# A change to a kernel

A Trainium2 kernel in Tile for eight cores. Each change is traced through the code before it is run; then its result is given, and at the end why.

## The inputs

From the reference program:

~~~python
D_MODEL = 1024
BATCH = 1
SEQ = 512
DEPTH = 1
RWKV_WIDTH = 512
HEAD_DIM = 64
N_HEADS = RWKV_WIDTH // HEAD_DIM
CONV_WIDTH = D_MODEL - RWKV_WIDTH
CONV_KERNEL = 31
CONV_PAD = CONV_KERNEL // 2
DECAY_LORA = 64
ICLR_LORA = 64
GATE_LORA = 160
N_DIR = 2
D_FF = 2816
LN_EPS = 1e-5
GN_EPS = 64e-5
NORM_EPS = 1e-12
DEEPNORM_ALPHA = (2.0 * DEPTH) ** 0.25
DEEPNORM_BETA = (8.0 * DEPTH) ** -0.25
SHIFT_COLS = 3 * RWKV_WIDTH + N_DIR * DECAY_LORA + N_DIR * ICLR_LORA + GATE_LORA
IN_COLS = SHIFT_COLS + 2 * CONV_WIDTH
RWKV_SPLITS = (RWKV_WIDTH, 2 * RWKV_WIDTH, 3 * RWKV_WIDTH,
               3 * RWKV_WIDTH + N_DIR * DECAY_LORA,
               3 * RWKV_WIDTH + N_DIR * DECAY_LORA + N_DIR * ICLR_LORA)
kernel_name = "hybrid_rwkv7_conformer_conv_deepnorm_encoder"
~~~

The reference program's inputs, by name, type and shape, before any split over the cores:

~~~text
x: bfloat16 [1, 512, 1024]
ffn1_w_in: bfloat16 [1, 1024, 5632]
ffn1_w_out: bfloat16 [1, 2816, 1024]
w_in: bfloat16 [1, 1024, 2976]
mu_prev: bfloat16 [1, 1952]
mu_next: bfloat16 [1, 1952]
w0: bfloat16 [1, 2, 512]
w2: bfloat16 [1, 2, 64, 512]
a0: bfloat16 [1, 2, 512]
a2: bfloat16 [1, 2, 64, 512]
g2: bfloat16 [1, 160, 512]
k_k: bfloat16 [1, 512]
k_a: bfloat16 [1, 512]
r_k: bfloat16 [1, 8, 64]
lnx_g: bfloat16 [1, 512]
lnx_b: bfloat16 [1, 512]
conv_dw: bfloat16 [1, 31, 512]
conv_b: bfloat16 [1, 512]
conv_ln_g: bfloat16 [1, 512]
conv_ln_b: bfloat16 [1, 512]
w_out: bfloat16 [1, 1024, 1024]
ffn2_w_in: bfloat16 [1, 1024, 5632]
ffn2_w_out: bfloat16 [1, 2816, 1024]
ln1_g: bfloat16 [1, 1024]
ln1_b: bfloat16 [1, 1024]
ln2_g: bfloat16 [1, 1024]
ln2_b: bfloat16 [1, 1024]
ln3_g: bfloat16 [1, 1024]
ln3_b: bfloat16 [1, 1024]
~~~

## The kernel

This version passes the check below. Parts that the changes do not touch are left out, as marked.

~~~python
import math
import concourse.bass as bass
from concourse import mybir, masks
F32 = mybir.dt.float32
BF = mybir.dt.bfloat16
I32 = mybir.dt.int32
ACT = mybir.ActivationFunctionType
OP = mybir.AluOpType
GROUP = [list(range(8))]
CORES = ("core_a", "core_b", "hbm")
ALPHA = 2.0 ** 0.25
S = math.exp(-0.5)
# ... lines 13 to 30 left out
class Kernel:
    def __init__(self, tc, ins, outs, pool, psum):
        self.tc, self.nc, self.ins, self.outs = tc, tc.nc, ins, outs
        self.pool, self.psum = pool, psum
        self.n = 0
    def sb(self, shape, dtype=BF, name=None, tag=None, bufs=1):
        self.n += 1
        name = (name or "t") + "_%d" % self.n
        if tag:
            return self.pool.tile(shape, dtype, name=name, tag=tag, bufs=bufs)
        return self.pool.tile(shape, dtype, name=name)
    def ps(self, shape, dtype=F32, tag="g", bufs=4):
        self.n += 1
        return self.psum.tile(shape, dtype, name="%s_%d" % (self.lab, self.n), tag=tag, bufs=bufs)
    lab = "p"
    wps = None
    def warm(self, n, cols=512):
        if self.wps is None:
            self.wps = self.psum.tile([128, 512], F32, name="warm", tag="warm", bufs=1)
        for _ in range(n):
            self.mm(self.wps[:, 0:cols], self.ident[:], self.ident[:].unsqueeze(1).broadcast_to([128, cols // 128, 128]))
    def mm(self, out, lhsT, rhs, start=True, stop=True, check=True):
        return self.nc.tensor.matmul(out, lhsT, rhs, start=start, stop=stop, skip_group_check=not check)
    def evac(self, eng, out, in_):
        if eng == "v":
            return self.nc.vector.tensor_copy(out, in_)
        return self.nc.scalar.copy(out, in_)
    def consts(self):
# ... lines 59 to 62 left out
        self.it = self.sb([128, 2, 64], I32, "iota")
        g.iota(self.it[:, 0, :], pattern=[[1, 64]], base=0, channel_multiplier=0)
        g.iota(self.it[:, 1, :], pattern=[[0, 64]], base=0, channel_multiplier=1)
        self.half = self.sb([128, 128], BF, "half")
        v.tensor_scalar(self.half[:], self.ident[:], 0.5, None, OP.mult)
        self.ones = self.sb([128, 128], BF, "ones")
        v.memset(self.ones[:], 1.0 / 1024.0)
        self.E = self.sb([128, 2, 64], BF, "E")
# ... lines 71 to 76 stand in the diff
        for t, c in ((self.bd1, 1.0), (self.bd64, 1.0 / 64.0), (self.bd512, 1.0 / 512.0)):
            v.memset(t[:], 0.0)
            v.memset(t[0:64, 0:64], c)
            v.memset(t[64:128, 64:128], c)
        self.onerow = self.sb([1, 128], BF, "onerow")
        v.memset(self.onerow[:], 1.0)
    def wkv_consts(self):
        v = self.nc.vector
        t, p = self.it[:, 0, :], self.it[:, 1, :]
        x = self.sb([128, 2, 64], I32, "xor")
        v.tensor_scalar(p, p, 63, None, OP.bitwise_and)
        v.tensor_tensor(x[:, 0, :], t, p, OP.bitwise_xor)
        v.tensor_tensor(x[:, 1, :], t, p, OP.subtract)
        tri = {}
        for nm, op in (("up_s", OP.is_gt), ("up_i", OP.is_ge), ("lo_s", OP.is_lt), ("lo_i", OP.is_le)):
            tri[nm] = self.sb([128, 64], BF, nm)
            v.tensor_scalar(tri[nm][:], x[:, 1, :], 0, None, op)
        self.tri = ((tri["up_i"], tri["up_s"], tri["lo_s"]), (tri["lo_i"], tri["lo_s"], tri["up_s"]))
        self.mpos, self.mneg = self.sb([128, 2, 64], BF, "mpos"), self.sb([128, 2, 64], BF, "mneg")
        self.mrev = self.sb([128, 64], BF, "mrev")
        for sl, a, i, b in ((slice(0, 64), "up_s", "up_i", "lo_s"), (slice(64, 128), "lo_s", "lo_i", "up_s")):
            v.tensor_copy(self.mpos[sl, 0, :], tri[a][sl])
            v.tensor_copy(self.mpos[sl, 1, :], tri[i][sl])
            v.tensor_scalar(self.mrev[sl], tri[b][sl], -1.0, None, OP.mult)
        v.tensor_scalar(self.mneg[:], self.mpos[:], -1.0, None, OP.mult)
        self.lvl = []
        for l in range(6):
            off = self.sb([128, 64], BF, "off%d" % l)
            xs = self.sb([128, 64], I32, "xsh", tag="xsh", bufs=2)
            v.tensor_scalar(xs[:], x[:, 0, :], l, None, OP.arith_shift_right)
            v.tensor_scalar(off[:], xs[:], 1, None, OP.is_equal)
            self.lvl.append(off)
        self.m2 = self.sb([128, 64], BF, "m2")
        v.tensor_tensor(self.m2[:], self.lvl[0][:], self.mrev[:], OP.mult)
# ... lines 111 to 127 left out
    def load_params(self):
        nc, ins, pid = self.nc, self.ins, self.pid
        P = self.sb([128, 128], BF, "P")
        nc.vector.memset(P[:], 0.0)
        row = [0]
        self.row = {}
# ... lines 134 to 141 left out
        for nm in ("ln1_g", "ln1_b"):
# ... lines 143 to 145 left out
        for nm, src in (("mpl", "mu_prev"), ("mnl", "mu_next")):
# ... lines 147 to 149 left out
        for nm in ("k_k", "k_a", "lnx_g", "lnx_b", "conv_b"):
# ... lines 151 to 155 left out
        for nm in ("conv_ln_g", "conv_ln_b"):
            put(nm, dup(ins[nm][0].rearrange("(m c) -> m c", c=64)), 8)
        for nm in ("ln2_g", "ln2_b", "ln3_g", "ln3_b"):
# ... lines 159 to 163 left out
    def load_params_dyn(self):
        r = self.row["mp_r"]
        for i, nm in enumerate(("mu_prev", "mu_next")):
            src = self.ins[nm][0, bass.ds(self.pid * 64, 1088)].rearrange("(j c) -> j c", c=64)[0:17:8]
# ... lines 168 to 174 left out
        self.prm = self.sb([128, 128], F32, "prm")
        nc.vector.tensor_copy(self.prm[:], pt[:, 0:128])
    def col(self, name, i=0, sl=slice(0, 128)):
        r = self.row[name] + i
        return self.prm[sl, r:r + 1]
    def derived(self):
# ... lines 181 to 194 left out
        cl = self.sb([128, 4], F32, "cl")
# ... lines 196 to 231 left out
    def load_mixer(self):
        nc, ins, pid = self.nc, self.ins, self.pid
# ... lines 234 to 246 left out
        for d in range(2):
            sl = slice(64 * d, 64 * d + 64)
            nc.gpsimd.dma_start(out=self.w2bd[sl, sl], in_=ins["w2"][0, d])
# ... lines 250 to 254 left out
    def after(self, dma, anchor):
        self.tc.add_manual_dep(dma.ins, anchor.ins.name,
                               mybir.DependencyInfo(mybir.DependencyClass.Sync, mybir.DependencyReason.DATA), reason="pace")
    def load_wout(self, anchor):
        self.wo = self.sb([128, 16, 1024], BF, "wo")
        src = self.ins["w_out"][0].rearrange("(r c) f -> c r f", c=64)
        for t in (1, 0):
            for h in range(2):
                for q in range(2):
                    r0 = t * 8 + q * 4
                    d = self.nc.sync.dma_start(out=self.wo[64 * h:64 * h + 64, r0:r0 + 4, :], in_=src[:, r0:r0 + 4, :])
                    self.after(d, anchor)
    def up_tile_bank(self):
        self.lab = "up"
        return self.ps([128, 2, 256], F32, tag="up", bufs=3)
    def up_mm(self, bank, w, j, k, xk):
        for g in range(2):
            self.mm(bank[0:HID[j], g, :], w[:, k, g, 128 * j:128 * j + HID[j]], xk,
                    start=(k == 0 and g == 0), stop=(k == 7 and g == 1), check=False)
    def swiglu(self, bank, hT, j):
        n = HID[j]
# ... lines 276 to 282 stand in the diff
            for i in range(2):
                m = 2 * m2 + i
# ... lines 285 to 291 stand in the diff
        with tc.collective(replica_groups=GROUP, shared_outs=[d for d, _, _ in pairs], sems=len(pairs)) as cc:
            incs = [cc.remote_dma_broadcast_einops(d, s, remote_sem=sem, **kw) for (d, s, kw), sem in zip(pairs, cc.sems)]
            for (d, _, _), sem, inc in zip(pairs, cc.sems, incs):
                cc.wait_inc(sem, inc, acquire=[d])
    def a2a(self, recv, send):
        self.bcast([(recv, send, dict(rearrange="R p S f -> S p R f"))])
    def sum8(self, recv):
        self.lab = "sum"
        z = self.ps([128, 256])
        for r in range(8):
            self.mm(z[:], self.half[:], recv[:, r, :], start=(r == 0), stop=(r == 7))
        return z
    def residual(self, zps, xo, n):
        v = self.nc.vector
        zz = self.sb([128, 8, 2, n], BF, "zz", tag="zz%d" % n, bufs=1 + (n == 32))
        v.scalar_tensor_tensor(zz[:, :, 0, :], xo, ALPHA, zps, OP.mult, OP.add)
        v.tensor_tensor(zz[:, :, 1, :], zz[:, :, 0, :], zz[:, :, 0, :], OP.mult)
        return zz
    def stats(self, zz, n):
        self.lab = "st"
        st = self.ps([128, 2, n])
        for m in range(8):
            self.mm(st[:], self.ones[:], zz[:, m], start=(m == 0), stop=(m == 7))
        return st
    def rstd(self, st, n, eps):
        v, s = self.nc.vector, self.nc.scalar
        var = self.sb([128, n], F32, "var", tag="var%d" % n, bufs=2)
        s.activation(var[:], st[:, 0, :], ACT.Square)
        v.tensor_tensor(var[:], st[:, 1, :], var[:], OP.subtract)
        v.tensor_scalar(var[:], var[:], 0.0, eps, OP.max, OP.add)
        s.activation(var[:], var[:], ACT.Ln)
        s.activation(var[:], var[:], ACT.Exp, scale=-0.5)
        return var
    def newton(self, var, n, parts=128, floor=1e-12):
        v = self.nc.vector
        if parts == 128:
# ... lines 328 to 347 stand in the diff
        v = self.nc.vector
        rs = self.rstd(st, n, 1e-5)
        zc = self.sb([128, 8, n], BF, "zc", tag="zc%d" % n, bufs=1 + (n == 32))
        v.tensor_tensor(zc[:], zz[:, :, 0, :], st[:, 0, :].unsqueeze(1).broadcast_to([128, 8, n]), OP.subtract)
        G, B = gains
        for f in range(0, n, 32):
            v.tensor_tensor(zc[:, :, f:f + 32], zc[:, :, f:f + 32], G[:], OP.mult)
        v.tensor_tensor(zc[:], zc[:], rs[:].unsqueeze(1).broadcast_to([128, 8, n]), OP.mult)
        for i, f in enumerate(range(0, n, 32)):
            v.tensor_tensor(out[i], zc[:, :, f:f + 32], B[:], OP.add)
    def run(self):
        tc = self.tc
        E = mybir.EngineType
        with tc.manual_schedule(engines={E.PE, E.Activation, E.DVE, E.SP}):
            self.body()
    def body(self):
        nc, ins, tc = self.nc, self.ins, self.tc
        x = ins["x"][0]
        self.xs = xs = self.sb([128, 4, 1024], BF, "x", tag="x")
        xq = lambda q: nc.sync.dma_start(out=xs[:, :, 256 * q:256 * q + 256],
# ... lines 368 to 379 stand in the diff
        w1, d1 = next(ld)
        xo_tok = self.sb([128, 8, 4, 32], BF, "xo_tok", tag="lall", bufs=2)[0:64].rearrange("p a b c -> p (a b c)")
        for h in range(2):
            nc.sync.dma_start(out=xo_tok[32 * h:32 * h + 32, :], in_=x[bass.ds(self.pid * 32 + 256 * h, 32), :])
        self.load_params_dyn()
        self.load_mixer()
# ... lines 386 to 401 stand in the diff
            self.swiglu(banks[j], h0, j)
        def up1(j, xk, w, h):
            b = self.up_tile_bank()
            for k in range(8):
                self.up_mm(b, w, j, k, xk(k))
            self.swiglu(b, h, j)
        x1k = lambda k: xT[1][:, k, :]
        up1(0, x1k, w1, h1)
# ... lines 410 to 424 stand in the diff
        nc.scalar.copy(x_own[:].rearrange("p m h f -> p (m h f)"), tp[:, 0:512])
        self.x1 = [self.sb([128, 8, 32], BF, "x1") for _ in range(2)]
        self.x1a = [self.sb([128, 8, 8, 32], BF, "x1a", tag="xa", bufs=2) for _ in range(2)]
        lraw = [self.sb([128, 4, 32], BF, "lraw") for _ in range(2)]
        lall = [self.sb([128, 8, 4, 32], BF, "lall", tag="lall", bufs=2) for _ in range(2)]
        rep = dict(repeat="R p f -> S p R f")
        fl3 = lambda t: t[:].rearrange("p r m f -> p r (m f)")
        fl2 = lambda t: t[:].rearrange("p m f -> p (m f)")
        def ln1_head(h):
            z = self.sum8(recv[h])
            return self.residual(z[:].rearrange("p (m f) -> p m f", m=8), x_own[:, :, h, :], 32)
        def ln1_tail(h, zz):
            st = self.stats(zz, 32)
            self.norm(zz, st, 32, self.gains[1], [self.x1[h][:]])
        def ln1_lora(h):
            lp = self.ps([128, 4, 32])
            for j, n in enumerate((128, 128, 128, 32)):
                for k in range(8):
                    self.mm(lp[0:n, j, :], self.wl[:, k, 128 * j:128 * j + n], self.x1[h][:, k, :], start=(k == 0), stop=(k == 7))
            nc.vector.tensor_copy(lraw[h][:, 0:3, :], lp[:, 0:3, :])
            nc.vector.tensor_copy(lraw[h][0:32, 3, :], lp[0:32, 3, :])
            return [(fl3(self.x1a[h]), fl2(self.x1[h]), rep), (fl3(lall[h]), fl2(lraw[h]), rep)]
        nc.gpsimd.memset(lraw[0][:, 3, :], 0.0)
        nc.gpsimd.memset(lraw[1][:, 3, :], 0.0)
# ... lines 449 to 494 stand in the diff
        w2, d2 = r
        def filler():
            self.project(1, (4,))
# ... lines 498 to 505 stand in the diff
            yield from wa
# ... lines 507 to 513 stand in the diff
                    live.remove(q)
            if next(fl, 0) == 0:
# ... lines 516 to 540 stand in the diff
        xk = [lambda k, h=h: x2a[h][:, :, k, :] for h in range(2)]
        fin = [self.sb([128, 256], BF, "fin") for _ in range(2)]
        fina = [self.sb([128, 8, 256], BF, "fina", tag="xT", bufs=2) for _ in range(2)]
        for j in range(3):
            up1(j, xk[0], w2, hh[0])
# ... lines 546 to 554 stand in the diff
        def ln3_norm(h, zz):
            st = self.stats(zz, 32)
            y = self.sb([128, 8, 32], BF, "y3")
            self.norm(zz, st, 32, self.gains[3], [y[:]])
            return y
        def ln3_out(h, y):
            tp = self.ps([128, 1024], BF)
# ... lines 562 to 567 left out
        def store(h):
            o = self.outs[0][0]
            for a in range(4):
# ... lines 571 to 584 stand in the diff
        self.warm(8)
        self.bcast([ln3_out(1, y)])
        store(1)
    th = None
    def mixer_buffers(self):
        g = self.nc.gpsimd
        self.raw = [self.sb([128, 516], BF, "raw") for _ in range(3)]
# ... lines 592 to 600 left out
    def project(self, h, js):
        self.lab = "pj"
        nc = self.nc
        if 4 in js:
            self.th = self.sb([128, 256], BF, "th")
        th = self.th
        for j in js:
            p = self.ps([128, 256])
            for k in range(8):
                self.anchor = self.mm(p[:], self.wm[:, k, j, :, :].rearrange("p a c -> p (a c)"), self.x1a[h][:, :, k, :],
                                      start=(k == 0), stop=(k == 7))
            o = 256 * h
            if j == 4:
                nc.scalar.activation(th[:], p[:], ACT.Tanh, scale=0.5)
            elif j == 3:
                nc.vector.scalar_tensor_tensor(self.u[0:64, o + 15:o + 271], th[0:64], 1.0, p[0:64], OP.add, OP.mult)
                nc.vector.scalar_tensor_tensor(self.u[64:128, o + 14:o + 270], th[64:128], 1.0, p[64:128], OP.add, OP.mult)
            else:
                nc.vector.tensor_copy(self.raw[j][0:64, o + 1:o + 257], p[0:64])
                nc.scalar.copy(self.raw[j][64:128, o + 2:o + 258], p[64:128])
# ... lines 621 to 624 left out
    def shift(self, j):
        p = self.ps([128, 512])
# ... lines 627 to 629 left out
    def lshift(self, j, n, mats):
        p = self.ps([128, 512])
# ... lines 632 to 634 left out
    def chunk_tiles(self):
        sb = self.sb
        self.GR = ((0, 192), (192, 512))
        self.SUB = ((0, 1, 2), (3, 4, 5), (6, 7))
        self.vt = [sb([128, len(ns), 64], BF, "vt") for ns in self.SUB]
        self.XS = [sb([128, 64], BF, "XS") for _ in range(8)]
# ... lines 641 to 644 left out
        self.vb = [sb([128, b - a], BF, "vb") for a, b in self.GR]
        self.vfull = sb([128, 256], BF, "vfull")
        self.gate = sb([128, 256], BF, "gate")
        self.bon = sb([128, 256], F32, "bon")
        self.ab, self.ak, self.MX, self.GT, self.H, self.R = ([None] * 8 for _ in range(6))
    def prep(self, gi):
        nc = self.nc
        v, s, g = nc.vector, nc.scalar, nc.gpsimd
        D = (slice(0, 64), slice(64, 128))
        sb = self.sb
        c0, c1 = self.GR[gi]
        w = c1 - c0
        nch = w // 64
        T = lambda name, dt=BF: sb([128, 320], dt, name, tag="p_" + name)[:, 0:w]
        TT = lambda o, a_, b_: v.tensor_tensor(o, a_, b_, OP.mult)
        def lsh(j, n, mats):
            p = self.ps([128, w])
            for i, off in enumerate((1, 0, 2)):
                self.mm(p[0:n], mats[0:n, i, :], self.lora[0:n, j, off + c0:off + c1], start=(i == 0), stop=(i == 2))
            return p
        def sh(j):
            p = self.ps([128, w])
# ... lines 667 to 670 left out
        wd = T("wd")
        s.activation(wd, p[:], ACT.Tanh)
        yield
        sig = sb([64, nch, 128], BF, "sig")
        for i0 in range(0, nch, 4):
            n = min(4, nch - i0)
            lw = self.ps([64, n, 128])
            for i in range(n):
                self.mm(lw[:, i, :], wd[:, 64 * (i0 + i):64 * (i0 + i) + 64], self.w2bd[:], start=True, stop=False)
                self.mm(lw[:, i, :], self.onerow[:, 0:64], self.w0row[:], start=False, stop=True)
            s.activation(sig[:, i0:i0 + n, :], lw[:], ACT.Tanh, scale=0.5)
        v.tensor_scalar(sig[:], sig[:], 0.5, 0.5, OP.mult, OP.add)
        yield
        kp = sh(1)
        sq, kraw, kb = T("sq"), T("kraw"), T("kb")
        s.activation(sq, kp[:], ACT.Square, scale=self.nkk[:])
        v.tensor_scalar(kraw, kp[:], self.nkk[:], None, OP.mult)
        v.tensor_copy(kb, kp[:])
        yield
        ex = [self.ps([128, w]) for _ in range(3)]
# ... lines 691 to 709 left out
        ath = T("ath")
# ... lines 711 to 714 left out
        nkk, nka, a, ka, kd = (T(n) for n in ("nkk", "nka", "a", "ka", "kd"))
# ... lines 716 to 722 left out
        rb = T("rb")
        s.copy(rb, rp[:])
        vp = sh(2)
        vb = self.vb[gi]
# ... lines 727 to 729 left out
        be, kap, beh, kah = (T(n) for n in ("be", "kap", "beh", "kah"))
# ... lines 731 to 736 left out
        g.tensor_tensor(self.rkd[:, c0:c1], rb, kd, OP.mult)
        self.grp = dict(ar=ar, be=be, kap=kap, beh=beh, kah=kah, e_in=e_in, vb=vb, c0=c0)
        if gi == 0:
            g.tensor_copy(self.vfull[0:64, 0:192], vb[0:64, :])
        else:
            g.tensor_copy(self.vfull[0:64, 192:256], vb[0:64, 0:64])
            g.tensor_copy(self.vfull[64:128, :], vb[64:128, 64:320])
    def gates(self):
        self.lab = "gate"
        nc = self.nc
        v, s = nc.vector, nc.scalar
        D = (slice(0, 64), slice(64, 128))
        gd = self.sb([128, 8, 256], BF, "gd", tag="xT", bufs=2)[:].rearrange("p a b -> p (a b)")[:, 0:1024].rearrange("p (a b) -> p a b", a=2)
        for half, (j, n) in enumerate(((2, 128), (3, 32))):
            p = self.ps([128, 512])
            for i, off in enumerate((1, 0, 2)):
                self.mm(p[0:n], self.dl[j][0:n, i, :], self.lora[0:n, j, off:off + 512], start=(i == 0), stop=(i == 2))
            s.activation(gd[0:n, half, :], p[0:n], ACT.Tanh, scale=0.5)
            v.tensor_scalar(gd[0:n, half, :], gd[0:n, half, :], 1.0, None, OP.add)
        yield
        gp = self.ps([128, 256])
# ... lines 758 to 760 left out
        s.copy(self.gate[:], gp[:])
        yield
    def bonus(self):
        self.lab = "bon"
        nc = self.nc
        v = nc.vector
        D = (slice(0, 64), slice(64, 128))
        bp = self.ps([128, 256])
        for h in range(2):
# ... lines 770 to 775 stand in the diff
        s = self.nc.scalar
        D = (slice(0, 64), slice(64, 128))
        cp = self.ps([128, 256], tag="up", bufs=3)
        for j0 in range(0, 16, 4):
            for j in range(j0, j0 + 4):
                for h in range(2):
                    self.mm(cp[D[h]], self.dwd[:, j, :], self.u[:, 256 * h + 2 * j:256 * h + 2 * j + 256], start=(j == 0), stop=(j == 15))
            yield
        csend, self.crecv = self.sb([128, 256], BF, "csend"), self.sb([128, 8, 32], BF, "crecv")
        s.activation(csend[:], cp[:], ACT.Identity, bias=self.col("conv_b"))
        self.a2a(self.crecv[:], csend[:].rearrange("p (s f) -> p s f", f=32))
        yield
    def wkv(self, si, gr, e0, e1):
        nc = self.nc
        v, s, g = nc.vector, nc.scalar, nc.gpsimd
        D = (slice(0, 64), slice(64, 128))
        sb = self.sb
        ns = self.SUB[si]
        N = len(ns)
        ar = gr["ar"]
        o = ns[0] - gr["c0"] // 64
        ch = lambda t, d, i: t[D[d], 64 * (o + i):64 * (o + i) + 64]
        E0 = self.E[:, 0, :]
        bN = lambda t: t.unsqueeze(1).broadcast_to([128, N, 64])
        bufs = dict(M=2, MT=2, T=2, lt=5)
        def t64(name):
            if name in bufs:
                return sb([128, 3, 64], BF, name, tag="%s_%d" % (name, si % 2), bufs=bufs[name])[:, 0:N]
            return sb([128, N, 64], BF, name)[:]
        pairs = [(i, d) for i in range(N) for d in range(2)]
        ab, ak = sb([128, N, 2, 64], BF, "ab"), sb([128, N, 2, 64], BF, "ak")
        f2 = lambda ap: ap.rearrange("p a t -> p (a t)")
        for dst, src, msk in ((ab, gr["be"], self.mneg), (ak, gr["kap"], self.mpos)):
            p = self.ps([128, N, 128])
            for i, d in pairs:
                self.mm(p[D[d], i, :], ch(src, d, i), f2(ar[D[d], o + i]))
            v.tensor_tensor(dst[:].rearrange("p n a t -> p n (a t)"), p[:],
                            f2(msk[:]).unsqueeze(1).broadcast_to([128, N, 128]), OP.mult)
            if dst is ab:
                p = self.ps([128, N, 64])
                for i, d in pairs:
                    self.mm(p[D[d], i, :], ar[D[d], o + i, 0, :], ch(gr["be"], d, i))
                M, MT = t64("M"), t64("MT")
                v.tensor_tensor(M, p[:], bN(self.m2[:]), OP.mult)
                v.tensor_tensor(M, M, bN(E0), OP.add)
                LT = ab[:, :, 0, :]
                v.tensor_tensor(MT, LT, bN(self.lvl[0][:]), OP.mult)
                v.tensor_tensor(MT, MT, bN(E0), OP.add)
                lt = [None] + [t64("lt") for _ in range(5)]
                for l in range(1, 6):
                    (v if l == 1 else g).tensor_tensor(lt[l], LT, bN(self.lvl[l][:]), OP.mult)
# ... lines 827 to 833 stand in the diff
        def side():
            for dst, src, idn in todo:
                p = self.ps([128, N, 64])
                for i, d in pairs:
                    self.mm(p[D[d], i, :], src(i, d), idn[D[d]])
                s.copy(dst, p[:])
                yield
            p = self.ps([128, N, 64])
            for i, d in pairs:
                self.mm(p[D[d], i, :], ak[D[d], i, 0, :], vt[D[d], i, :])
            s.copy(X[:, :, 1, :], p[:])
            yield
        sd = side()
        for l in range(1, 6):
            Tm = t64("T")
            p = self.ps([128, N, 64])
            for i, d in pairs:
                self.mm(p[D[d], i, :], lt[l][D[d], i, :], M[D[d], i, :])
            self.evac(e0, Tm, p[:])
            next(sd, None)
            yield
            if l < 5:
                p = self.ps([128, N, 64])
# ... lines 857 to 859 left out
                v.tensor_tensor(M2, p[:], M, OP.add)
                M = M2
            pt = self.ps([128, N, 64])
            for i, d in pairs:
                self.mm(pt[D[d], i, :], Tm[D[d], i, :], MT[D[d], i, :], start=True, stop=False)
                self.mm(pt[D[d], i, :], E0[D[d]], MT[D[d], i, :], start=False, stop=True)
# ... lines 866 to 869 left out
        for _ in sd:
# ... lines 871 to 888 left out
        for i, d in pairs:
            self.mm(p[D[d], i, :], bt[D[d], i, :], MX[D[d], i, 1, :], start=True, stop=False)
            self.mm(p[D[d], i, :], kt[D[d], i, :], vt[D[d], i, :], start=False, stop=True)
        s.copy(H, p[:])
        p = self.ps([128, N, 64])
        for i, d in pairs:
            self.mm(p[D[d], i, :], MX[D[d], i, 0, :], ab[D[d], i, 1, :])
        v.tensor_tensor(R, p[:], ar[:, o:o + N, 1, :], OP.add)
# ... lines 897 to 899 left out
        yield
    def step(self, d, n, to):
        self.lab = "stp"
        sl = (slice(0, 64), slice(64, 128))[d]
        p = self.ps([128, 64], tag=("up", "g")[d], bufs=(3, 4)[d])
        self.mm(p[sl], self.E[sl, 0, :], self.H[n][sl], start=True, stop=False)
        self.mm(p[sl], self.GT[n][sl], self.XS[n][sl], start=False, stop=True)
        self.evac("va"[d], self.XS[to][sl], p[sl])
    def rwkv_out(self, cl):
# ... lines 909 to 911 left out
        D = (slice(0, 64), slice(64, 128))
        sb = self.sb
        Y = self.ps([128, 4, 64], tag="up", bufs=3)
        for i in range(7):
# ... lines 916 to 918 left out
            if i == 0:
                for n in range(8):
                    o = Y[D[n // 4], n % 4, :]
                    vt = [self.vt[k][:, n - ns[0], :] for k, ns in enumerate(self.SUB) if n in ns][0]
                    self.mm(o, self.MX[n], self.ab[n], start=(n % 4 == 0), stop=False, check=False)
# ... lines 924 to 959 stand in the diff
        v, s = nc.vector, nc.scalar
        sb = self.sb
        crecv = self.crecv
# ... lines 963 to 980 stand in the diff
        D = (slice(0, 64), slice(64, 128))
        if t == 1:
            self.mix = [self.ps([128, 8, 32], tag="up", bufs=3) for _ in range(2)]
        for m in range(8):
            for r in range(8):
                for h in range(2):
                    first = t == 1 and m == 0 and r == 0
                    last = t == 0 and m == 7 and r == 7
                    self.mm(self.mix[h][:, m, :], self.wo[D[h], 8 * t + r, 128 * m:128 * m + 128], src[D[h], r, :],
                            start=first, stop=last, check=False)
def kernel(tc, ins, outs):
    with tc.sbuf_pool(name="sbuf", bufs=1) as pool, tc.psum_pool(name="psum", bufs=1) as psum:
        Kernel(tc, ins, outs, pool, psum).run()
~~~

## The check

Each version is built for the chip and then run in the instruction-level simulator with its race detector on. The run must end, and the outputs must be finite and agree with the reference within bounds. A version can fail by a data race, a semaphore race, a deadlock, NaN or inf, wrong values, a read of memory that it has not written, or a refusal by the build. The simulator fills memory that was never written with NaN and refuses most reads of bytes that still belong to an earlier tile. Tile gives a tile its slot at its first write; tiles of one tag take their slots in the order in which the code first writes them, while other ready work may be reordered; a deadlock over slots is found when the kernel is built. The race detector takes semaphore waits and drains, with what follows from them, as order. Queue order serves between TensorE's matmuls and transposes, except in the row-tile case below; on another engine it does not order a compute instruction's write after an earlier compute instruction's read, whatever the distance. It also counts as data races, when nothing orders them, two engines on one PSUM bank and 32-partition quadrant, reads included; two matmuls from different row tiles of one tiling mode into one bank and quadrant; and two Pool instructions in which different Q7 cores both read or both write the same 16 partitions, the cores being counted from each operand's start partition. A wait on an engine's compute instruction covers its earlier compute instructions. Most reads of SBUF or PSUM bytes last written under another tensor's name are refused, padding included.

## Change 1, to the kernel above

~~~diff
--- before.py
+++ after.py
@@ -71,6 +71,8 @@
         v.tensor_tensor(
             self.E[:], self.ident[:, 0:64].unsqueeze(1).broadcast_to([128, 2, 64]),
             self.ident[:, 64:128].unsqueeze(1).broadcast_to([128, 2, 64]), OP.add)
+        self.cen = self.sb([128, 64], BF, "cen")
+        v.tensor_scalar(self.cen[:], self.E[:, 0, :], -1.0 / 64.0, None, OP.add)
         self.nE = self.sb([128, 64], BF, "nE")
         v.tensor_scalar(self.nE[:], self.E[:, 0, :], -1.0, None, OP.mult)
         self.bd1, self.bd64, self.bd512 = (self.sb([128, 128], BF, n) for n in ("bd1", "bd64", "bd512"))
@@ -276,7 +278,7 @@
         sg = self.sb([128, 256], BF, "sg", tag="sg", bufs=2)
         self.nc.scalar.activation(sg[0:n], bank[0:n, 0, :], ACT.Silu)
         self.nc.vector.tensor_tensor(hT[0:n, j, :], bank[0:n, 1, :], sg[0:n], OP.mult)
-    def down(self, hT, d, send, ms):
+    def down(self, hT, d, send, ms, engs="va"):
         self.lab = "dn"
         for m2 in ms:
             bank = self.ps([128, 2, 256])
@@ -285,7 +287,7 @@
                 for j in range(3):
                     self.mm(bank[:, i, :], d[0:HID[j], j, 128 * m:128 * m + 128], hT[0:HID[j], j, :],
                             start=(j == 0), stop=(j == 2))
-            self.evac("va"[m2 % 2], send[:, :, 2 * m2:2 * m2 + 2, :].rearrange("p s m f -> p m s f"),
+            self.evac(engs[m2 % 2], send[:, :, 2 * m2:2 * m2 + 2, :].rearrange("p s m f -> p m s f"),
                       bank[:].rearrange("p m (s f) -> p m s f", s=8))
     def bcast(self, pairs):
         tc = self.tc
@@ -328,20 +330,23 @@
             v.tensor_scalar(var[:], var[:], floor, None, OP.max)
         y = self.sb([parts, n], F32, "rs")
         t = self.sb([parts, n], F32, "rt")
-        v.tensor_scalar(y[:].bitcast(I32), var[:].bitcast(I32), 1, None, OP.arith_shift_right)
-        v.tensor_scalar(y[:].bitcast(I32), y[:].bitcast(I32), -1, 0x5F3759DF, OP.mult, OP.add)
-        for _ in range(3):
+        v.tensor_scalar(y[:].bitcast(I32), var[:].bitcast(I32), -0.5, 0x5F3759DF, OP.mult, OP.add)
+        for _ in range(2):
             v.tensor_tensor(t[:], y[:], y[:], OP.mult)
             v.scalar_tensor_tensor(t[:], var[:], -0.5, t[:], OP.mult, OP.mult)
             v.scalar_tensor_tensor(y[:], t[:], 1.5, y[:], OP.add, OP.mult)
         return y
-    def gain_tiles(self, ln):
+    def gain_tiles(self, ln, half=False):
         g = self.nc.gpsimd
         out = []
         for nm in ("_g", "_b"):
             t = self.sb([128, 8, 32], BF, ln + nm)
             r = self.row[ln + nm]
-            g.tensor_copy(t[:], self.prm[:, r:r + 8].unsqueeze(2).broadcast_to([128, 8, 32]))
+            src = self.prm[:, r:r + 8].unsqueeze(2).broadcast_to([128, 8, 32])
+            if half:
+                g.tensor_scalar(t[:], src, 0.5, None, OP.mult)
+            else:
+                g.tensor_copy(t[:], src)
             out.append(t)
         return out
     def norm(self, zz, st, n, gains, out):
@@ -368,12 +373,14 @@
                                          in_=x[:, 256 * q:256 * q + 256].rearrange("(t p) f -> p t f", p=128))
         nc.scalar.preload_act_table(ACT.Silu)
         xq(0)
+        xq(1)
         self.pid = nc.sync.partition_id()
         self.consts()
         self.load_params()
         ld = self.load_ffn(1, 4)
         next(ld)
-        for q in range(1, 4):
+        next(ld)
+        for q in range(2, 4):
             next(ld)
             xq(q)
         next(ld)
@@ -386,16 +393,20 @@
         self.warm(12, 256)
         xT = [self.sb([128, 8, 256], BF, "xT", tag="xT", bufs=2) for _ in range(2)]
         banks = [self.up_tile_bank() for _ in range(3)]
-        for q in range(4):
+        def xt(q):
             for k in (2 * q, 2 * q + 1):
                 tp = self.ps([128, 1024], BF)
                 for t in range(4):
                     nc.tensor.transpose(tp[:, 128 * t:128 * t + 128], xs[:, t, 128 * k:128 * k + 128], self.ident[:])
                 nc.vector.tensor_copy(xT[0][:, k, :], tp[:, 0:256])
                 nc.scalar.copy(xT[1][:, k, :], tp[:, 256:512])
+        xt(0)
+        for q in range(4):
             for k in (2 * q, 2 * q + 1):
                 for j in range(3):
                     self.up_mm(banks[j], w1, j, k, xT[0][:, k, :])
+                if q < 3 and k == 2 * q:
+                    xt(q + 1)
         x_own = self.sb([128, 8, 2, 32], BF, "x_own")
         h0, h1 = (self.sb([128, 3, 256], BF, "hT") for _ in range(2))
         for j in range(3):
@@ -410,15 +421,17 @@
         send = [self.sb([128, 8, 8, 32], BF, "send", tag="send", bufs=2) for _ in range(2)]
         recv = [self.sb([128, 8, 256], BF, "recv", tag="recv", bufs=2) for _ in range(2)]
         flat = lambda t: t[:].rearrange("p s m f -> p s (m f)")
-        self.wkv_consts()
         self.down(h0, d1, send[0], range(4))
         self.a2a(recv[0][:], flat(send[0]))
         self.params_transpose()
         up1(1, x1k, w1, h1)
-        self.derived()
+        self.wkv_consts()
         up1(2, x1k, w1, h1)
         nc.scalar.preload_act_table_set("natural_log_exp_and_others")
         self.gains = {i: self.gain_tiles("ln%d" % i) for i in (1, 2, 3)}
+        self.gains["c"] = self.gain_tiles("conv_ln", True)
+        self.gneps = self.sb([128, 1], F32, "gneps")
+        nc.gpsimd.memset(self.gneps[:], 64e-5)
         tp = self.ps([128, 1024], BF)
         for m in range(8):
             nc.tensor.transpose(tp[:, 64 * m:64 * m + 64], xo_tok[:, 128 * m:128 * m + 128], self.ident[0:64, 0:64])
@@ -449,46 +462,46 @@
         self.mixer_buffers()
         self.chunk_tiles()
         zz = ln1_head(0)
-        self.down(h1, d1, send[1], range(2))
+        self.down(h1, d1, send[1], range(2), "aa")
         ln1_tail(0, zz)
-        self.down(h1, d1, send[1], range(2, 4))
-        self.warm(4)
+        self.down(h1, d1, send[1], range(2, 4), "aa")
+        self.warm(2)
         self.bcast([(recv[1][:], flat(send[1]), dict(rearrange="R p S f -> S p R f"))] + ln1_lora(0))
+        self.derived()
+        self.warm(6)
+        zz = ln1_head(1)
+        self.project(0, (1,))
+        ln1_tail(1, zz)
         self.conv_taps()
-        self.warm(8)
-        self.project(0, (1, 0))
-        zz = ln1_head(1)
-        self.project(0, (2,))
-        ln1_tail(1, zz)
+        self.project(0, (0, 2))
+        self.bcast(ln1_lora(1))
         nc.scalar.preload_act_table_set("exp_and_others")
-        self.project(0, (4, 3))
         self.lora_in(0, lall[0])
         pa = self.prep(0)
         next(pa)
-        self.bcast(ln1_lora(1))
-        for _ in pa:
-            pass
-        wa = self.wkv(0, self.grp, "v", "a")
-        for _ in range(5):
-            next(wa)
-            self.warm(1)
+        self.project(0, (4,))
+        next(pa)
+        self.project(0, (3,))
+        next(pa)
+        next(pa)
+        pb = self.prep(1)
         self.lora_in(1, lall[1])
-        pb = self.prep(1)
-        def proj_b():
-            next(pb)
-            self.project(1, (1,))
-            yield
-            next(pb)
-            self.project(1, (0,))
-            yield
-            next(pb)
-            self.project(1, (2,))
-            self.load_wout(self.anchor)
-            yield
-            for _ in pb:
-                yield
-        for _ in proj_b():
-            next(wa, None)
+        self.project(1, (1,))
+        next(pa)
+        next(pb)
+        self.project(1, (0,))
+        next(pa, None)
+        next(pb)
+        self.project(1, (2,))
+        self.load_wout(self.anchor)
+        ga = self.grp
+        next(pb)
+        wa = self.wkv(0, ga, "v", "a")
+        next(pb)
+        next(wa)
+        next(pb)
+        next(wa)
+        next(pb, None)
         ld = self.load_ffn(2, 2)
         for r in ld:
             pass
@@ -498,8 +511,8 @@
             yield
             self.project(1, (3,))
             yield
+            yield from self.conv()
             yield from self.gates()
-            yield from self.conv()
             yield from self.bonus()
         fl = filler()
         def first():
@@ -507,7 +520,7 @@
             for i in range(3):
                 self.step(0, i, i + 1)
                 yield
-        live = [first(), self.wkv(1, self.grp, "v", "a"), self.wkv(2, self.grp, "a", "a")]
+        live = [first(), self.wkv(1, self.grp, "a", "a"), self.wkv(2, self.grp, "a", "a")]
         while live:
             for q in list(live):
                 if next(q, 0) == 0:
@@ -516,25 +529,21 @@
                 self.warm(1)
         for _ in fl:
             pass
-        cl = self.conv_ln()
-        self.rwkv_out(cl)
-        yc = self.yc
-        self.out_proj(1, yc)
-        self.warm(8)
+        self.rwkv_out(self.conv_ln())
         self.out_proj(0, self.yrecv)
         x2 = [self.sb([128, 8, 32], BF, "x2") for _ in range(2)]
         x2a = [self.sb([128, 8, 8, 32], BF, "x2a", tag="xa", bufs=2) for _ in range(2)]
-        zz = self.sb([128, 8, 2, 64], BF, "zz2", tag="zz64")
+        zz = [self.residual(self.mix[h][:], self.x1[h][:], 32) for h in range(2)]
+        self.warm(3)
+        st = []
         for h in range(2):
-            f = slice(32 * h, 32 * h + 32)
-            nc.vector.scalar_tensor_tensor(zz[:, :, 0, f], self.x1[h][:], ALPHA, self.mix[h][:], OP.mult, OP.add)
-        nc.vector.tensor_tensor(zz[:, :, 1, :], zz[:, :, 0, :], zz[:, :, 0, :], OP.mult)
-        self.warm(4)
-        st = self.stats(zz, 64)
-        self.norm(zz, st, 64, self.gains[2], [x2[0][:], x2[1][:]])
+            st.append(self.stats(zz[h], 32))
+            self.warm(1)
+        for h in range(2):
+            self.norm(zz[h], st[h], 32, self.gains[2], [x2[h][:]])
         nc.scalar.preload_act_table(ACT.Silu)
         self.bcast([(fl3(x2a[h]), fl2(x2[h]), rep) for h in range(2)])
-        self.warm(22)
+        self.warm(15)
         send = [self.sb([128, 8, 8, 32], BF, "send", tag="send", bufs=2) for _ in range(2)]
         recv = [self.sb([128, 8, 256], BF, "recv", tag="recv", bufs=2) for _ in range(2)]
         hh = [self.sb([128, 3, 256], BF, "hT") for _ in range(2)]
@@ -546,9 +555,6 @@
         up1(0, xk[1], w2, hh[1])
         self.down(hh[0], d2, send[0], range(4))
         self.a2a(recv[0][:], flat(send[0]))
-        up1(1, xk[1], w2, hh[1])
-        up1(2, xk[1], w2, hh[1])
-        nc.scalar.preload_act_table_set("natural_log_exp_and_others")
         def ln3_head(h):
             z = self.sum8(recv[h])
             return self.residual(z[:].rearrange("p (m f) -> p m f", m=8), x2[h][:], 32)
@@ -571,14 +577,16 @@
                 eng = (nc.sync, nc.scalar)[a % 2]
                 eng.dma_start(out=o[256 * h:256 * h + 256, 256 * a:256 * a + 256].rearrange("(r f) c -> f r c", f=32),
                               in_=fina[h][32 * a:32 * a + 32, :, :])
+        up1(1, xk[1], w2, hh[1])
         zz = ln3_head(0)
-        self.down(hh[1], d2, send[1], range(2))
+        up1(2, xk[1], w2, hh[1])
+        nc.scalar.preload_act_table_set("natural_log_exp_and_others")
         y = ln3_norm(0, zz)
-        self.down(hh[1], d2, send[1], range(2, 4))
+        self.down(hh[1], d2, send[1], range(4), "aa")
         pair = ln3_out(0, y)
         self.bcast([(recv[1][:], flat(send[1]), dict(rearrange="R p S f -> S p R f")), pair])
         store(0)
-        self.warm(12)
+        self.warm(7)
         zz = ln3_head(1)
         self.warm(3)
         y = ln3_norm(1, zz)
@@ -770,6 +778,8 @@
             self.mm(bp[D[h]], self.rkb[:], self.rkd[:, 256 * h:256 * h + 256])
         v.tensor_tensor(self.bon[:], bp[:], self.vfull[:], OP.mult)
         v.tensor_scalar(self.bon[:], self.bon[:], self.col("lnx_b"), None, OP.add)
+        v.tensor_tensor(self.bon[:], self.bon[:], self.gate[:], OP.mult)
+        v.tensor_scalar(self.gate[:], self.gate[:], self.col("lnx_g"), None, OP.mult)
         yield
     def conv(self):
         self.lab = "cv"
@@ -827,7 +837,7 @@
         yield
         X = sb([128, N, 2, 64], BF, "X")
         bt, kt, vt = t64("bt"), t64("kt"), self.vt[si]
-        todo = [(vt[:], lambda i, d: ch(gr["vb"], d, i), E0),
+        todo = [(vt[:], lambda i, d: ch(gr["vb"], d, i), self.cen[:]),
                 (X[:, :, 0, :], lambda i, d: ar[D[d], o + i, 0, :], E0),
                 (bt, lambda i, d: ch(gr["beh"], d, i), self.nE[:]),
                 (kt, lambda i, d: ch(gr["kah"], d, i), E0)]
@@ -924,36 +934,30 @@
                     self.mm(o, vt, self.ak[n], start=False, stop=False, check=False)
             else:
                 self.warm(1, 256)
+            next(cl, None)
+            next(cl, None)
+            next(cl, None)
+        for _ in cl:
+            pass
         nc.scalar.preload_act_table_set("natural_log_exp_and_others")
         for n in (3, 4, 2, 5, 1, 6, 0, 7):
             self.mm(Y[D[n // 4], n % 4, :], self.XS[n][:], self.R[n], start=False, stop=(n in (0, 7)), check=False)
-        yy = sb([128, 2, 256], BF, "yy")
+        y2, yg = sb([128, 256], BF, "y2"), sb([128, 256], F32, "yg")
         yf = Y[:].rearrange("p n t -> p (n t)")
-        v.tensor_copy(yy[:, 0, :], yf)
-        v.tensor_tensor(yy[:, 1, :], yy[:, 0, :], yy[:, 0, :], OP.mult)
+        s.activation(y2[:], yf, ACT.Square)
+        v.tensor_tensor(yg[:], yf, self.gate[:], OP.mult)
+        self.warm(1)
+        st = self.ps([128, 256])
+        self.mm(st[:], self.bd64[:], y2[:])
+        var = sb([128, 256], F32, "gv")
+        s.activation(var[:], st[:], ACT.Ln, bias=self.gneps[:])
+        s.activation(var[:], var[:], ACT.Exp, scale=-0.5)
+        v.tensor_tensor(yg[:], yg[:], var[:], OP.mult)
+        ysend, self.yrecv = sb([128, 256], BF, "ysend"), sb([128, 8, 32], BF, "yrecv")
+        v.tensor_tensor(ysend[:], yg[:], self.bon[:], OP.add)
+        self.a2a(self.yrecv[:], ysend[:].rearrange("p (s f) -> p s f", f=32))
+        self.out_proj(1, self.yc)
         self.warm(2)
-        st = self.ps([128, 2, 256])
-        self.mm(st[:].rearrange("p a b -> p (a b)"), self.bd64[:], yy[:].rearrange("p a b -> p (a b)"))
-        msq, var = sb([128, 256], F32, "gm"), sb([128, 256], F32, "gv")
-        s.activation(msq[:], st[:, 0, :], ACT.Square)
-        yn = sb([128, 256], F32, "yn")
-        v.tensor_tensor(yn[:], yy[:, 0, :], st[:, 0, :], OP.subtract)
-        v.tensor_tensor(var[:], st[:, 1, :], msq[:], OP.subtract)
-        v.tensor_scalar(var[:], var[:], 0.0, 64e-5, OP.max, OP.add)
-        s.activation(var[:], var[:], ACT.Ln)
-        s.activation(var[:], var[:], ACT.Exp, scale=-0.5)
-        v.tensor_scalar(yn[:], yn[:], self.col("lnx_g"), None, OP.mult)
-        v.tensor_tensor(yn[:], yn[:], var[:], OP.mult)
-        v.tensor_tensor(yn[:], yn[:], self.bon[:], OP.add)
-        ysend, self.yrecv = sb([128, 256], BF, "ysend"), sb([128, 8, 32], BF, "yrecv")
-        v.tensor_tensor(ysend[:], yn[:], self.gate[:], OP.mult)
-        self.a2a(self.yrecv[:], ysend[:].rearrange("p (s f) -> p s f", f=32))
-        for _ in cl:
-            self.warm(2)
-        self.yc = sb([128, 8, 32], BF, "yc")
-        nc.scalar.preload_act_table(ACT.Silu)
-        s.activation(self.yc[:], self.czc[:], ACT.Silu)
-        nc.scalar.preload_act_table_set("natural_log_exp_and_others")
     def conv_ln(self):
         self.lab = "cln"
         nc = self.nc
@@ -963,18 +967,42 @@
         cz = sb([128, 8, 2, 32], BF, "cz")
         v.tensor_copy(cz[:, :, 0, :], crecv[:])
         v.tensor_tensor(cz[:, :, 1, :], crecv[:], crecv[:], OP.mult)
-        st = self.ps([128, 2, 32])
+        yield
+        st = self.ps([128, 2, 32], tag="up", bufs=3)
         for r in range(8):
             self.mm(st[:], self.bd512[:], cz[:, r], start=(r == 0), stop=(r == 7))
         yield
-        rs = self.rstd(st, 32, 1e-5)
-        zc = sb([128, 8, 32], F32, "czc")
-        v.tensor_tensor(zc[:], crecv[:], st[:, 0, :].unsqueeze(1).broadcast_to([128, 8, 32]), OP.subtract)
-        v.tensor_tensor(zc[:], zc[:], rs[:].unsqueeze(1).broadcast_to([128, 8, 32]), OP.mult)
-        g8 = lambda nm: self.prm[:, self.row[nm]:self.row[nm] + 8].unsqueeze(2).broadcast_to([128, 8, 32])
-        v.tensor_tensor(zc[:], zc[:], g8("conv_ln_g"), OP.mult)
-        v.tensor_tensor(zc[:], zc[:], g8("conv_ln_b"), OP.add)
-        self.czc = zc
+        mean, var = sb([128, 32], F32, "cmean"), sb([128, 32], F32, "cvar")
+        v.tensor_copy(mean[:], st[:, 0, :])
+        v.tensor_tensor(var[:], mean[:], mean[:], OP.mult)
+        yield
+        v.tensor_tensor(var[:], st[:, 1, :], var[:], OP.subtract)
+        v.tensor_scalar(var[:], var[:], 0.0, 1e-5, OP.max, OP.add)
+        yield
+        y, t = sb([128, 32], F32, "crs"), sb([128, 32], F32, "crt")
+        v.tensor_scalar(y[:].bitcast(I32), var[:].bitcast(I32), -0.5, 0x5F3759DF, OP.mult, OP.add)
+        zc = sb([128, 8, 32], BF, "czc")
+        b = lambda t: t[:].unsqueeze(1).broadcast_to([128, 8, 32])
+        v.tensor_tensor(zc[:], crecv[:], b(mean), OP.subtract)
+        yield
+        for _ in range(2):
+            v.tensor_tensor(t[:], y[:], y[:], OP.mult)
+            yield
+            v.scalar_tensor_tensor(t[:], var[:], -0.5, t[:], OP.mult, OP.mult)
+            yield
+            v.scalar_tensor_tensor(y[:], t[:], 1.5, y[:], OP.add, OP.mult)
+            yield
+        G, B = self.gains["c"]
+        v.tensor_tensor(zc[:], zc[:], b(y), OP.mult)
+        yield
+        v.tensor_tensor(zc[:], zc[:], G[:], OP.mult)
+        v.tensor_tensor(zc[:], zc[:], B[:], OP.add)
+        yield
+        th = sb([128, 8, 32], BF, "cth")
+        s.activation(th[:], zc[:], ACT.Tanh)
+        yield
+        self.yc = sb([128, 8, 32], BF, "yc")
+        v.scalar_tensor_tensor(self.yc[:], th[:], 1.0, zc[:], OP.add, OP.mult)
         yield
     def out_proj(self, t, src):
         self.lab = "op"
~~~

### Trace

1. Hunks in order.
 - consts: new `cen` = E − 1/64.
 - `down`: new argument `engs`.
 - `newton`: one float-scaled instruction replaces shift and multiply; two iterations.
 - `gain_tiles`: Pool `tensor_scalar` by 0.5 when `half`.
 - body start: `xq(1)` and a second `next(ld)` moved earlier; loop is `range(2, 4)`.
 - transposes: helper `xt`, one q ahead.
 - `derived()` moved after the first bcast; `gains["c"]` and `gneps` added.
 - mixer: prep, project and wkv reordered; `ga` saved.
 - filler: conv before gates; wkv(1) evacuates with "a","a".
 - tail: per-half LN2, `out_proj(1)` inside `rwkv_out`, up1 and down reordered.
 - bonus: folds the gate into bon and lnx_g into gate.
 - wkv: vt goes through `cen`.
 - `rwkv_out`, `conv_ln`: new norm arithmetic; st takes tag "up".

2. `cen`: `v.tensor_scalar(self.cen[:], self.E[:, 0, :], -1.0 / 64.0, None, OP.add)` is SBUF to SBUF on VectorE. E[p, t] is 1 where t equals p mod 64, so `cen` is I − J/64 on each 64-partition half. In `side`, `mm(p[D[d], i, :], src(i, d), idn[D[d]])` gives vb^T·cen. src is [64 channels, 64 tokens], so the output [token, t] is v minus its channel mean. Output Y is linear in v through the state, vt and H, and value channels are its rows, so Y's mean over channels is zero. 1/64 is exact in bf16, and 63/64 is too. Does any v path remain uncentred? X[:, :, 1, :] uses vt, H uses vt, and Y uses vt. The bonus uses vfull from vb, untouched, and is added after the norm. The algebra holds.

3. Group norm: old code used E[y²] − mean², then rstd. New `y2 = Square(yf)`, `bd64` mean, `Ln(st + gneps)`, `Exp(-0.5 ·)`. With mean zero the variance equals the mean square. Old result: (yn·lnx_g·rstd + bon)·gate. New: yf·(gate·lnx_g)·rstd + bon·gate. In bonus the order is `bon·gate` first, then `gate·lnx_g`. That is the right order. gate must exist by then: filler runs `yield from self.gates()` before `yield from self.bonus()`, and `s.copy(self.gate[:], gp[:])` precedes. `gate` is written in place as bf16, with one extra rounding of small size.

4. PSUM access in `rwkv_out`: `s.activation(y2, yf)` on ScalarE and `v.tensor_tensor(yg, yf, gate)` on VectorE both read Y's bank. Is there a collision? Both touch one bank and all quadrants, reads included. Tile's bank tracker serialises any same-bank pair of two engines within a tensor; Y is one tensor, so a wait is made. VectorE takes one PSUM input, yf; gate is SBUF. `gneps` is [128,1] F32 by Pool memset, before its read as bias; tracked. Y is [128,4,64] F32, 1 KiB, one bank.

5. PSUM slots. Tags: "g" 4 buffers, "up" 3, "warm" 1, total 8 banks. `conv_ln`'s `st = self.ps([128, 2, 32], tag="up", bufs=3)` now shares "up" with Y, with steps of d=0, conv's `cp` and `self.mix`. In `rwkv_out`, Y takes a slot, and steps rotate through "up" for d=0 and "g" for d=1. The step order in lines 916 to 918 is left out. st is written between steps: first `next(cl)` writes cz, second does the st matmuls, third copies mean. So within i=0 the st is allocated, and its last reader is `var = st[:,1] − var`, the fourth yield section, at i=1. Y is live until after the loop. With three slots: Y, then st, then steps. Rotation: Y slot A; st slot C; the first d=0 step after it slot B; the next d=0 step waits for slot A or B? If slots come from a free pool, B frees after evac. If rotation is strict, the third tile after Y would want A, held by Y, but the old code already put several d=0 steps behind Y in the same rotation with 3 buffers, so a free pool is what serves. Between two d=0 steps, B is freed by VectorE's evac of the step, issued before. The next d=0 step can use B, and C frees after the VectorE reads. No cycle: all waiters follow their releasers in each queue.

6. mix allocation: `out_proj(1, self.yc)` is now inside `rwkv_out` after the a2a, allocating two "up" tiles. Live "up" tiles then: Y, last read by `yg`'s multiply, earlier in program order; st freed. Two slots free at once. `out_proj(1)` needs `self.yc`, set by the drained `cl` (`for _ in cl: pass`) before. Count of `next(cl)`: 7 × 3 = 21 against the yields: cz, st, mean, var, y/zc, 6 in the loop, y-mult, G/B, tanh, final = 15. It is complete before the loop ends. After `out_proj(1)`, `self.warm(2)`, then `out_proj(0, yrecv)` with `last` true at t=0. `start` only for t==1, m=0, r=0, per h: matmuls from row tiles h=0 and 1 go to different banks mix[0], mix[1]. The order t=1 then t=0 is unchanged.

7. conv_ln arithmetic. `gains["c"]` = 0.5·gain, 0.5·bias. zc = z/2; th = tanh(z/2); yc = (th+1)·z/2 = z·sigmoid(z) = silu. Right. Newton seed: `tensor_scalar(y.bitcast(I32), var.bitcast(I32), -0.5, 0x5F3759DF, mult, add)`. VectorE computes in fp32, integer inputs converted. The bits of var, about 1.06e9, times −0.5 plus 1.597e9 give about 1.07e9; rounding to 24 bits loses up to 64–128 units in 2^23, relative 1e-5. The old version also did the mult and add in fp32. Two iterations after 3.4% seed error: 0.17%, then about 5e-6. Fine. Is `-0.5` legal with an int32 stream? For an arithmetic op an immediate is fp32 whatever the other dtype, so it is. In `newton`, y and t tiles are as before.

8. `yf` dtype operands: `v.tensor_tensor(var, st[:,1,:], var)`, one PSUM input. `mean` copied out first, so `mean·mean` is SBUF. `rstd` mixed use gone. crecv is bf16. Legal.

9. Pool: `g.tensor_scalar(t[:], src, 0.5, None, OP.mult)` reads prm, [128, 8, 32] broadcast, all in SBUF. Both start at partition 0, so each core keeps its own 16 partitions; the added memset `gneps` also starts at 0. The prm row `conv_ln_g` is put by load_params; `self.prm` is filled in `params_transpose`, issued before.

10. Moves of `derived()` and `wkv_consts()`. `derived` makes, in left-out lines, nkk, dl and such; its readers could be `conv_taps`, `project`, `lora_in`, `prep`. New place: after the first bcast, before `ln1_head(1)` and `project(0, (1,))`. Between old and new place stand, among others, `gains` (prm only), `mixer_buffers`, `chunk_tiles`, `ln1_head(0)`, `down`, `ln1_lora(0)`. `ln1_lora` reads `self.wl`, a loaded weight; whether `derived` touches `wl` stands in left-out lines, and the verdict does not rest on it. `chunk_tiles` and `mixer_buffers` have left-out parts too. `wkv_consts` needs only `it`, made in consts; `derived` and it use distinct names as far as printed.

11. Prep interleave. prep's printed yields: after wd, after sig, after kb, and others in left-out lines. `self.grp = dict(...)` is set at the end of prep. `ga = self.grp` is read after `next(pa)` ×1, ×1, ×2, ×1 and `next(pa, None)`: six resumes. `next(pa, None)` shows that the generator may end there; whether it does depends on left-out yields. pb has resumes: next ×5 then `next(pb, None)`, also six, the same count. The old code's `proj_b` took three next(pb), then drained. If prep had five yields, both end at the sixth resume, and five plain `next` calls do not raise. The code is consistent with that.

12. T tiles share tags `p_name`, bufs 1: `wd` of prep(1) waits for prep(0)'s readers. pb's first resume comes after pa's fifth, and pb's `wd`, and at the second its `sig`, come late. Does the interleaving close a slot loop? pa's fifth resume is before pb's first; pa's sixth is before pb's second. With `wd` last read by pa's second section, pb's first section is clear. pb's `sq`, `kraw`, `kb` come in its third resume, after pa's end. But tiles of ga (`be`, `kap`, `beh`, `kah`, tags `p_be` and so on) are read by wa: `gr["be"]`, `gr["kap"]` in the first section of wkv(0), and `gr["beh"]`, `gr["kah"]`, `gr["vb"]` in `side`. pb writes be, kap, beh, kah in its last sections.

13. Follow that. Old order: wa got five `next` before pb began, then one per proj_b yield, so the `side` matmuls on beh and kah were issued before pb's end. New order: `wa = self.wkv(0, ga…)`, `next(pb)` (4th is after `project(1,(2,))`, i.e. pb's 3rd; then 4th), `next(wa)` 1st, `next(pb)` 5th, `next(wa)` 2nd, `next(pb, None)` 6th. Correcting the counting: pb resumes are after `next(pa)` 1st, 2nd, 3rd, 4th, 5th, 6th. At the 6th, pb writes `be, kap, beh, kah = T(n)`, if these stand in its last section. wa's 1st resume runs through a yield in the M section; its 2nd reaches the next printed yield, the first in the level loop after `next(sd, None)`, which issues only the vt task of `todo`. So bt (reading beh) and kt (reading kah) matmuls come in later `next(sd)` calls, in program order after pb's first write to new `beh`, `kah`.

14. Is that a cycle? `p_beh` has bufs=1. The new `beh` of pb needs a slot that old `beh` holds until its last reader, the bt matmul of wa. That matmul stands later. VectorE, if it makes that write, stops at the write of the new beh. The bt matmul stands behind, on PE, pb's and wa's own work: wa's M, Tm evacuations on VectorE ("v" for e0, and `M2` by `v.tensor_tensor`). If VectorE writes new beh, it waits for PE's bt matmul, which follows the level-1 M2 on VectorE, behind the waiting write: a cycle. Do the tags really share? `T = lambda name: sb([128, 320], dt, name, tag="p_" + name)` gives `p_beh` with the default `bufs=1`, shared by gi=0 and gi=1. The width is 320 for both.

15. Could the writes lie so late that wa has drained? `beh`, `kah` writes are in lines 731 to 736, before `self.grp = dict(...)`, with no printed yield after. wkv(1, self.grp, …) is built right after, so pb must have finished by then, while wa's remaining sections run in `first()`. So the writes come at or before pb's 6th resume, and wa has had only two resumes. Could left-out lines 827–833 of wkv stage beh and kah earlier? The printed diff shows `todo` there with `bt` and `kt` as the third and fourth entries, taken one per `next(sd, None)`. The hunk prints `yield` before `X = sb(...)`, so resume 1 ends there and resume 2 issues the first entry only, at the level-1 yield. So bt and kt reads follow the new first writes.

16. Order of slots: tiles of one tag are first written in code order, and the old beh is released only after all its accessors. The code runs under `tc.manual_schedule(engines={PE, Activation, DVE, SP})`, so those queues keep the written order. If Pool writes beh, then that write alone would be held, with the work that needs it; wa's `g.tensor_tensor(lt[l]…)` precede. The PE would then continue to bt unless its work needs the held write's results. `rkd`, `vfull` on Pool come later and feed bonus, in the filler. Then the new `vb` of group 1 is its own buffer, and new kah is used by wkv(1), in the `live` loop, where `first()` runs first per round. In round one wkv(1) runs only to its first yield, using ar, be and kap: not beh. wkv(1)'s bt comes at its later resume, behind wa's, which is one or more resumes ahead. That would survive.

17. So the engine for beh and kah decides, in left-out lines 731 to 736; `g` is bound in prep and used at the printed `rkd` line. The be and kap readers close: wa's first section reads `gr["be"]`, `gr["kap"]` before pb's 6th. `ar` is read by X and R in later sections, but it carries an extra axis (`ar[D[d], o + i, 0, :]`), so it is not a [128,320] T slice; its allocation is not printed.

18. The reordered tail: `recv[0]` sum8 after `up1(1)`; `fina` tag "xT" unaffected. `down(..., "aa")` only moves evacuations. In `ln3`, `zz = ln3_head(0)` uses one "g" tile and `zz32` 2 buffers; LN2's two zz take both of tag `zz32`, freed by norm. Both are read before the next allocation. No loop.

19. Weighing. The arithmetic closes at each step. The riskiest access is pb's rewrite of `p_beh` and `p_kah` while wa still has bt and kt to read; step 13 establishes the order and step 17 leaves its engine unseen. A build-time slot cycle is the likeliest fault if any, but Pool placement of these writes keeps PE free, and the deliberate two-resume spacing fits it. The forecast leans narrowly to a pass with D as the rival.

Verdict before the run: it passes the check (chance of passing: 54 in 100).

### Result

The version deadlocked.

~~~text
concourse.bass_interp.DeadlockException: Deadlock detected!
Tile beh_250_1218 (needed by I-1224, InstTensorTensor from kernel.py::667) is waiting for a slot of tag 'p_beh' of pool 'sbuf' (bufs=1); all of that tag's slots are held by beh_195_1008.
Tile pj_272_1304 (needed by I-1305, InstMatmult from kernel.py::53) is waiting for a slot of tag 'g' of pool 'psum' (bufs=4); all of that tag's slots are held by pj_254_1237, pj_260_1263, pj_261_1271, pj_269_1294.
If the tiles on a line above must be live at the same time, raise bufs= for their tag or give some of them another tag.
Core 0, ins I-1225, InstTensorTensor from kernel.py::667 deadlocked waiting for instruction I-1224, InstTensorTensor from kernel.py::667 to start in instruction I-1225
Core 0, ins I-1245, InstTensorTensor from kernel.py::870 deadlocked waiting for instruction I-1225, InstTensorTensor from kernel.py::667 to start in instruction I-1245
Core 0, ins I-1270, InstTensorTensor from kernel.py::822 deadlocked waiting for instruction I-1245, InstTensorTensor from kernel.py::870 to start in instruction I-1270
Core 0, ins I-1280, InstTensorTensor from kernel.py::829 deadlocked waiting for instruction I-1270, InstTensorTensor from kernel.py::822 to start in instruction I-1280
Core 0, ins I-1281, InstTensorTensor from kernel.py::830 deadlocked waiting for instruction I-1280, InstTensorTensor from kernel.py::829 to complete in instruction I-1281
Core 0, ins I-1282, InstTensorTensor from kernel.py::832 deadlocked waiting for instruction I-1270, InstTensorTensor from kernel.py::822 to complete in instruction I-1282
Core 0, ins I-1282, InstTensorTensor from kernel.py::832 deadlocked waiting for instruction I-1281, InstTensorTensor from kernel.py::830 to start in instruction I-1282
Core 0, ins I-1283, InstTensorTensor from kernel.py::833 deadlocked waiting for instruction I-1282, InstTensorTensor from kernel.py::832 to complete in instruction I-1283
[cut]
~~~

## Trying a fix

Steps 13 and 14 found it: I-1224 is prep's `TT`, so VectorE holds the `M2` of wkv(0), I-1245, before `beh_195_1008` is read. `beh` and `kah` need two slots. The same slip: wkv(2) now starts with wkv(0) at level 1, sharing `M_0`, which needs a third slot.

~~~diff
--- before.py
+++ after.py
@@ -664,5 +664,5 @@
         w = c1 - c0
         nch = w // 64
-        T = lambda name, dt=BF: sb([128, 320], dt, name, tag="p_" + name)[:, 0:w]
+        T = lambda name, dt=BF: sb([128, 320], dt, name, tag="p_" + name, bufs=1 + (name in ("beh", "kah")))[:, 0:w]
         TT = lambda o, a_, b_: v.tensor_tensor(o, a_, b_, OP.mult)
         def lsh(j, n, mats):
@@ -808,5 +808,5 @@
         E0 = self.E[:, 0, :]
         bN = lambda t: t.unsqueeze(1).broadcast_to([128, N, 64])
-        bufs = dict(M=2, MT=2, T=2, lt=5)
+        bufs = dict(M=3, MT=2, T=2, lt=5)
         def t64(name):
             if name in bufs:
~~~

Both groups' `beh` and `kah` can now be live. At level 2, wkv(0) writes a new `M` while reading its old one and wkv(2) holds its first: three slots. `MT` and `T` likely turn over in two, being filled from PSUM after their readers. The patch adds 1280 + 768 = 2048 bytes per partition, likely to fit. Pool waits for `lt` slots and the untested tail remain risks, so the odds are only moderately good. Chance of passing: 62 in 100.

The patched version passed the check.

The run confirms the two edits together, not on a chip. The patch cures the slot cycle: `prep(1)` can write `beh` and `kah` while the old ones are unread. No run tested the third `M` slot alone, so its need is unproven, and the account of `MT` rests on left-out lines. The interleaving stays; the price is 2048 bytes per partition. Issuing more `next(wa)` before the end of `pb`, as the old order did, should also clear `beh` and `kah`, but no run tested that here.

## Why change 1 failed

A slot is released only after all accesses to its tile, and a queue named in `manual_schedule` keeps the written order. So a write that waits for a slot must not stand ahead of work that the old tile's last readers need. The kernel before the change shared the tag too, but resumed `wa` eight times before the fourth resume of `pb`, which kept the late writes of `prep(1)` clear of those readers.

On a chip. The build stops while the instructions are being ordered, so no program exists and nothing reaches a chip.

The trace in hindsight. Steps 12 to 15 found the cycle. Step 17 left the engine open, and step 19 then took a supposition as fact: "Pool placement of these writes keeps PE free". No line supported that. The printed `TT = lambda o, a_, b_: v.tensor_tensor(o, a_, b_, OP.mult)` binds prep's multiply helper to VectorE, whereas prep's Pool multiply is spelled out as `g.tensor_tensor(self.rkd[:, c0:c1], rb, kd, OP.mult)`. That made step 14's branch the likelier one.

Step 19 then counted "the deliberate two-resume spacing" as evidence, although step 13 had shown that two resumes are too few. Step 13 had also named the old spacing, and with it the protection that was gone; step 19 did not use it. The trace never checked the `t64` tags, which `wkv(0)` and `wkv(2)` share, against the new spacing. The patched version adds a slot for `M` there, which no run tested alone.

Step 13's "pb resumes are after `next(pa)` 1st, 2nd, 3rd, 4th, 5th, 6th" is false: the first resume of `pb` follows the fifth of `pa`. Its conclusion of two `wa` resumes before the last of `pb` is right.

To carry over. When a change interleaves two generators whose tiles share a tag with too few slots for both, count the resumes until the first one's last reader is issued and compare with the second one's first write. If that write comes first and stands, on an in-order engine, ahead of work that the readers need, it is a deadlock.
